# A change to a kernel

A Trainium2 kernel in raw Bass. Each change is traced through the code before it is run; then its result is given, and at the end why.

## The inputs

From the reference program:

~~~python
D_MODEL = 1024
BATCH = 1
SEQ = 1024
DEPTH = 2
DEC_BATCH = 8
DEC_SEQ = 1
PAST_LEN = 2048
PAGE_SIZE = 128
N_EVEN = (DEPTH + 1) // 2
N_ODD = DEPTH // 2
HA = 4
DA = D_MODEL // (4 * HA)
DVA = 2 * DA
HB = 4
DKB = D_MODEL // (2 * HB)
DVB = D_MODEL // (2 * HB)
C_QKV_B = 2 * HB * DKB + HB * DVB
GDN_CONV = 4
GDN_CHUNK = 64
D_CONV = D_MODEL
CONV_W = 31
D_FF = -(-8 * D_MODEL // (3 * 256)) * 256
NUM_BUCKETS = 32
MAX_DISTANCE = 128
QBLOCK = 128
RMS_EPS = 1e-6
LN_EPS = 1e-5
IN_SIZES = (HA * 2 * DA, HA * 2 * DA, HA * DVA, C_QKV_B, HB * DVB, HB, HB)
IN_COLS = sum(IN_SIZES)
IN_SPLITS = tuple(int(s) for s in np.cumsum(IN_SIZES)[:-1])
MIX_OUT = HA * DVA + HB * DVB
kernel_name = 'hybrid_diffattn_gdn_conformer_step'
~~~

The reference program's inputs, by name, type and shape:

~~~text
x_prompt: float32 [1, 1024, 1024]
x_sample: float32 [8, 1, 1024]
cache_attn_k: float32 [1, 160, 128, 4, 128]
cache_attn_v: float32 [1, 160, 128, 4, 128]
page_table: int32 [8, 16]
state_gdn_conv: float32 [1, 8, 3, 1536]
state_gdn_s: float32 [1, 8, 4, 128, 128]
state_conv_buf: float32 [1, 8, 30, 1024]
norm_mix: float32 [2, 1024]
norm_ffn: float32 [2, 1024]
norm_final: float32 [1024]
w_in: float32 [1, 1024, 3592]
w_out: float32 [1, 1024, 1024]
gdn_conv_w: float32 [1, 4, 1536]
gdn_A_log: float32 [1, 4]
gdn_dt_bias: float32 [1, 4]
gdn_norm_w: float32 [1, 128]
lam_q1: float32 [1, 64]
lam_k1: float32 [1, 64]
lam_q2: float32 [1, 64]
lam_k2: float32 [1, 64]
diff_subln_w: float32 [1, 128]
rel_bias: float32 [32, 4]
conv_w_pw1: float32 [1, 1024, 2048]
conv_b_pw1: float32 [1, 2048]
conv_w_dw: float32 [1, 31, 1024]
conv_b_dw: float32 [1, 1024]
conv_ln_g: float32 [1, 1024]
conv_ln_b: float32 [1, 1024]
conv_w_pw2: float32 [1, 1024, 1024]
conv_b_pw2: float32 [1, 1024]
ffn_w_gate: float32 [2, 1024, 2816]
ffn_w_up: float32 [2, 1024, 2816]
ffn_w_down: float32 [2, 2816, 1024]
~~~

## The kernel

This version passes the check below. Parts that the changes do not touch are left out, as marked.

~~~python
import math
from contextlib import ExitStack
import numpy as np
import concourse.bass as bass
from concourse import mybir
F32, I32, U8, F32R = mybir.dt.float32, mybir.dt.int32, mybir.dt.uint8, mybir.dt.float32r
ALU = mybir.AluOpType
ACT = mybir.ActivationFunctionType
AX = mybir.AxisListType
ds = bass.ds
P = 128
D = 1024
KD = D // P
# ... lines 14 to 16 left out
TT = T + B
NCH = 3
CH = TT // NCH
# ... lines 20 to 35 left out
V_MIX0, V_MIX1, V_FFN0, V_FFN1, V_FIN, V_BA, V_BG, V_BDW, V_LG, V_LB, V_BPW2, V_WDW = range(12)
# ... lines 37 to 66 left out
class Chain:
    def __init__(self, eng, sem):
        self.eng, self.sem, self.n, self.i, self.per = eng, sem, 0, None, 0
    def __call__(self, ins):
        ins.then_inc(self.sem, 1)
        self.n += 1
        self.eng.wait_ge(self.sem, self.n if self.i is None else self.i * self.per + self.n)
    def lagged(self, ins):
        ins.then_inc(self.sem, 1)
        self.n += 1
        self.eng.wait_ge(self.sem, self.n - 1 if self.i is None else self.i * self.per + (self.n - 1))
    def settle(self):
        self.eng.wait_ge(self.sem, self.n if self.i is None else self.i * self.per + self.n)
    def enter(self, i, per_round):
        self.i, self.per, self.start = i, per_round, self.n
    def leave(self, rounds):
        assert self.n - self.start == self.per, (self.n - self.start, self.per)
        self.n = self.start + rounds * self.per
        self.i = None
class Marks:
    def __init__(self, sem, **steps):
        self.sem, self.steps = sem, steps
    def wait(self, eng, name, n=1):
        before = list(self.steps)[:list(self.steps).index(name)]
        eng.wait_ge(self.sem, sum(self.steps[x] for x in before) + n)
class Gemm:
    def __init__(self, sems, rounds, last=(2, 5, 8, 11)):
        self.full, self.free = sems["full"], sems["free"]
        self.last = last
        self.per, self.rounds = last[3] + 1, rounds
        self.jobs0 = sems["jobs"]
        sems["jobs"] += self.per * rounds
    def grant(self, eng, parities):
        if self.jobs0 == 0:
            for p in parities:
                eng.sem_inc(self.free[p], 3)
    def wait_bank(self, pe, i, j):
        pe.wait_ge(self.free[j % 2], i * (self.per // 2) + (self.jobs0 // 2 + j // 2 + 1))
    def wait_full(self, eng, i, j):
        eng.wait_ge(self.full, i * self.per + (self.jobs0 + j + 1))
    def wait_read(self, eng, i, j):
        self.wait_pair(eng, i, j, j % 2)
    def wait_pair(self, eng, i, j, parity):
        eng.wait_ge(self.free[parity], i * (self.per // 2) + (self.jobs0 // 2 + j // 2 + 4))
    def wait_all_read(self, eng):
        for p in (0, 1):
            eng.wait_ge(self.free[p], 3 + (self.jobs0 + self.rounds * self.per) // 2)
def build(nc, a, o):
    with ExitStack() as ctx:
        def sb(name, shape, dt=F32):
            return ctx.enter_context(nc.sbuf_tensor(name, shape, dt))
        def sem(name):
            return ctx.enter_context(nc.semaphore(name))
        bank = ctx.enter_context(nc.psum_tensor("bank", [P, 8, 512], F32))
        place = {"res_a": -(-nc.sbuf_base // 32) * 32}
        res_a = sb("res_a", [P, KD, TT])
        res_b = sb("res_b", [P, KD, TT])
# ... lines 124 to 130 left out
        rstd = sb("rstd", [P, NCH, CH])
# ... lines 132 to 138 left out
        vec = sb("vec", [P, KD, NV])
        gcw = sb("gcw", [P, 12, GW])
        gst = sb("gst", [P, 12, B, GW - 1])
        sbias = sb("sbias", [P, 3, H])
        gate0 = sb("gate0", [P, 2, H])
        hw = sb("hw", [P, 2])
        lam = sb("lam", [P, 8])
        pages = sb("pages", [1, P], I32)
        place["aw"] = -(-nc.sbuf_base // 32) * 32
        aw = sb("aw", [P, B, PG, H])
        gnew = sb("gnew", [P, 12, GW - 1 + B])
        wba = sb("wba", [P, KD, 32])
        fold = sb("fold", [P, 2 * H])
        sq = sb("sq", [P, 12, B])
        probs = sb("probs", [P, B, PG, 2 * H])
        state = sb("state", [P, H, P])
        state_flat = state[:].rearrange("p h e -> p (h e)")
        small = sb("small", [P, 512])
        park = nc.dram_tensor("park", (P, KD * TT), F32, kind="Internal")
        vn_rows = nc.dram_tensor("vn_rows", (1, B * H * P), F32, kind="Internal")
        brow = nc.dram_tensor("brow", (P, H, 384), F32, kind="Internal")
        brow_one = nc.dram_tensor("brow_one", (1, H, 384), F32, kind="Internal")
        decay_rows_out = nc.dram_tensor("decay_rows", (NB * H, P), F32, kind="Internal")
        def tiles(n0, n):
            return big[:, n0 * TT:(n0 + n) * TT].rearrange("p (n t) -> p n t", n=n)
        def flat(off, *shape, parts=P):
            n = int(np.prod(shape))
            v = big[0:parts, off:off + n]
            names = "abc"[:len(shape)]
            if len(shape) == 1:
                return v
            return v.rearrange(f"p ({' '.join(names)}) -> p {' '.join(names)}", **{k: s for k, s in zip(names[1:], shape[1:])})
        def vcol(v, k):
            return vec[:, k, v:v + 1]
        xrows = flat(8192, NB, D)
        merge_words = flat(16384, 2 * LEVELS * P).bitcast(I32)
        ROWS = 16384 + 2 * LEVELS * P
        vrows = flat(ROWS, D, parts=NV)
        grows = flat(ROWS + D, CQ, parts=GW)
        srows = flat(ROWS + D + CQ, CQ, parts=B * (GW - 1))
        hot = flat(ROWS + D + 2 * CQ, 384, parts=NBUCKET)
        aw_room = aw[:].rearrange("p b g h -> p (b g h)")
        hots = aw_room[0:NBUCKET, 0:3 * P].rearrange("p (a m) -> p a m", a=3)
        rel = aw_room[0:NBUCKET, 384:384 + H]
        lamv = aw_room[0:DA, 392:396]
# ... lines 184 to 190 stand in the diff
        xt_act = sem("xt_act")
        xt_dve = sem("xt_dve")
        set_mm = sem("set_mm")
        lam_prod = sem("lam_prod")
        set_dve = sem("set_dve")
        lam_exp = sem("lam_exp")
        bias_io = sem("bias_io")
        dve_step, pool_step = sem("dve_step"), sem("pool_step")
        w_in = [sem(f"w_in{s}") for s in range(4)]
        w_rounds = [0, 0]
        n_sq, n_acc = sem("n_sq"), sem("n_acc")
        n_mm = sem("n_mm")
        n_log = sem("n_log")
        n_rstd = sem("n_rstd")
        n_out = sem("n_out")
        LN_EXP = "natural_log_exp_and_others"
        def chunk(c):
            return slice(c * CH, (c + 1) * CH)
        def norm_square(act, nn, c, m, x):
            q = 3 * nn + c
            if m == 0 and q:
                act.wait_ge(n_mm, q)
            elif m == 1 and q:
                act.wait_ge(n_acc, 3 * q)
            elif m >= 2:
                act.wait_ge(n_acc, 3 * q + m - 1)
            s = 2 * min(m, 1)
            act.activation(tmp[:, s:s + 2, :], x[:, 2 * m:2 * m + 2, chunk(c)], ACT.Square).then_inc(n_sq, 1)
        def norm_squares(act, nn, c, x, ready=None):
            for m in range(KD // 2):
                if ready:
                    ready(c, m)
                norm_square(act, nn, c, m, x)
        def norm_add_one(dve, nn, c, m):
            q = 3 * nn + c
            dve.wait_ge(n_sq, 4 * q + m + 1)
            if m >= 2:
                dve.wait_ge(n_acc, 3 * q + m - 1)
            dve.tensor_tensor(tmp[:, 0:2, :], tmp[:, 0:2, :], tmp[:, 2:4, :], ALU.add).then_inc(n_acc, 1)
        def norm_add(dve, nn, c):
            for m in range(1, KD // 2):
                norm_add_one(dve, nn, c, m)
        def norm_mm(pe, nn, c):
            q = 3 * nn + c
            pe.wait_ge(n_acc, 3 * q + 3)
# ... lines 236 to 240 left out
        def norm_root(act, nn, c, eps=1e-6, at=None):
            q = 3 * nn + c
            act.wait_ge(n_mm, q + 1)
            act.activation(rstd[:, c, :], bank[:, 6 + q % 2 if at is None else at, 0:CH], ACT.Ln, scale=1.0 / D, bias=eps).then_inc(n_log, 1)
            act.wait_ge(n_log, q + 1)
            act.activation(rstd[:, c, :], rstd[:, c, :], ACT.Exp, scale=-0.5).then_inc(n_rstd, 1)
        def norm_apply(dve, nn, c, x, out, wv, ks=range(KD)):
            dve.wait_ge(n_rstd, 3 * nn + c + 1)
            for k in ks:
                dve.scalar_tensor_tensor(out[:, k, chunk(c)], x[:, k, chunk(c)], vcol(wv, k), rstd[:, c, :],
                                         ALU.mult, ALU.mult).then_inc(n_out, 1)
        def load_slab(sp, g, i, s, source, before):
            if not isinstance(i, int):
                g.wait_full(sp, i, g.last[s] - g.per)
            elif i:
                g.wait_full(sp, i - 1, g.last[s])
            elif before is not None:
                before.wait_full(sp, before.rounds - 1, before.last[s])
            w = source(i, s)
            sp.dma_start(wring[:, s, 0:w.shape[1], :], w).then_inc(w_in[s], 16)
        def stream(sp, g, source, before, room={}):
            for s in range(4):
                if s in room:
                    room[s]()
                load_slab(sp, g, 0, s, source, before)
            with sp.Fori(1, g.rounds) as i:
                for s in range(4):
                    load_slab(sp, g, i, s, source, before)
        def job(pe, g, i, j, slots, rhs, ready=None):
            g.wait_bank(pe, i, j)
            total, k = sum(n for _, n in slots), 0
            for s, n in slots:
                for kk in range(n):
                    if ready:
                        ready(k)
                    mm = pe.matmul(bank[:, j % 6, 0:CH], wring[:, s, kk, :], rhs(k, j), start=(k == 0), stop=(k == total - 1))
                    k += 1
            mm.then_inc(g.full, 1)
            return mm
        def wait_slab(pe, i, s):
            pe.wait_ge(w_in[s], 16 * (i + w_rounds[1] + 1))
        def cols(w, n):
            return w.rearrange("(k p) n -> p k n", p=P)[:, :, ds(n * P, P)]
        g_sems = {"full": sem("job_full"), "free": [sem("bank_free_even"), sem("bank_free_odd")], "jobs": 0}
        g_att = Gemm(g_sems, 3)
        w_in0 = a["w_in"].rearrange("e k n -> (e k) n")
        blk = ctx.enter_context(nc.Block())
# ... lines 288 to 294 stand in the diff
            for n in range(3):
                rows(n)
            slab(0)
            for n in range(3, NB):
                rows(n)
            for n in range(1, 4):
                slab(n)
            lams = [a[k].rearrange("o (d u) -> (o d) u", u=1) for k in ("lam_q1", "lam_q2", "lam_k1", "lam_k2")]
            rest = [(grows, a["gdn_conv_w"].rearrange("o w d -> (o w) d")),
                    (srows, a["state_gdn_conv"].rearrange("o b w d -> (o b w) d")), (triu[:], a["c_triu"]), (causal[:], a["c_causal"]),
                    (merge_words, a["c_merge"]), (halves[:].rearrange("p a m -> p (a m)"), a["c_halves"]),
                    (hot, a["c_hot"]), (hots.rearrange("p a m -> p (a m)"), a["c_hots"]), (rel, a["rel_bias"]),
                    (pages[:], a["page_table"].rearrange("(o b) g -> o (b g)", o=1)),
                    (gate0[:, 0, :], a["gdn_A_log"].broadcast_to([P, H])), (gate0[:, 1, :], a["gdn_dt_bias"].broadcast_to([P, H])),
                    (hw[:, 0:1], a["diff_subln_w"].rearrange("o (d u) -> (o d) u", u=1)),
                    (hw[:, 1:2], a["gdn_norm_w"].rearrange("o (d u) -> (o d) u", u=1))]
            rest += [(lamv[:, q:q + 1], lams[q]) for q in range(4)]
            assert 16 * len(rest) == CONSTS
            for dst, src in rest:
                sp.dma_start(dst, src).then_inc(const_in, 16)
        CONSTS = 16 * 18
        VECS = 16 * 9
        def setup_act_loads(act):
            act.dma_start(vrows[V_MIX0:V_MIX0 + 2, :], a["norm_mix"]).then_inc(x_in[0], 16)
            act.dma_start(xsrows, a["x_sample"].rearrange("b o d -> (b o) d")).then_inc(vecs_in, 16)
            rows = [(a["norm_ffn"], V_FFN0, 2), (a["norm_final"].rearrange("(o d) -> o d", o=1), V_FIN, 1),
                    (a["conv_b_pw1"].rearrange("o (g d) -> (o g) d", g=2), V_BA, 2), (a["conv_b_dw"], V_BDW, 1),
                    (a["conv_ln_g"], V_LG, 1), (a["conv_ln_b"], V_LB, 1), (a["conv_b_pw2"], V_BPW2, 1),
                    (a["conv_w_dw"].rearrange("o w d -> (o w) d"), V_WDW, CW)]
            for src, r, m in rows:
# ... lines 325 to 332 stand in the diff
            for k in range(KD):
                mm = pe.transpose(bank[:, TURN[n] + k // 4, k % 4 * P:(k % 4 + 1) * P], xrows[:, n, k * P:(k + 1) * P], ident[:, :])
            mm.then_inc(xt_full, 1)
        def token_copy_act(act, n):
            act.wait_ge(xt_full, n + 1)
            act.activation(res_a[:, 0:4, n * P:(n + 1) * P], bank[:, TURN[n], :].rearrange("p (k t) -> p k t", k=4), ACT.Copy).then_inc(xt_act, 1)
        def token_copy_dve(dve, n):
            dve.wait_ge(xt_full, n + 1)
            dve.tensor_copy(res_a[:, 4:8, n * P:(n + 1) * P], bank[:, TURN[n] + 1, :].rearrange("p (k t) -> p k t", k=4)).then_inc(xt_dve, 1)
        def tokens_there(eng, n):
            eng.wait_ge(xt_act, n)
            eng.wait_ge(xt_dve, n)
        def att_dst(i, t, c):
# ... lines 346 to 352 stand in the diff
        x_parked = sem("x_parked")
        ATT_X, ATT_W = 12 * TT, 20 * TT
        att_xh = rounded("att_xh", "big", ATT_X, [P, KD, TT])
        att_xl = rounded("att_xl", "res_a", 0, [P, KD, TT])
        att_wh = [rounded(f"att_wh{u}", "big", ATT_W + u * D, [P, D]) for u in range(2)]
        att_wl = [rounded(f"att_wl{s}", "wring", s * SLAB * P, [P, D]) for s in range(4)]
        att_raw = [wring[:].rearrange("p s k n -> p s (k n)")[:, s, 0:D] for s in range(4)]
        wh_done, w_cut = sem("wh_done"), sem("w_cut")
        xh_done, x_cut = sem("xh_done"), sem("x_cut")
        ATT_UNITS = 8
        def att_cut_high(act, n):
            i, s = n // 4, n % 4
            act.wait_ge(w_in[s], 16 * (i + 1))
            if n >= 6:
                g_att.wait_full(act, (n - 2) // 4, g_att.last[(n - 2) % 4])
            act.activation(att_wh[n % 2][:, :], att_raw[s], ACT.Copy).then_inc(wh_done, 1)
        def att_cut_low(pool, n):
            pool.wait_ge(wh_done, n - 3)
            pool.tensor_tensor(att_wl[n % 4][:, :], att_raw[n % 4], att_wh[n % 2][:, :].bitcast(F32), ALU.subtract).then_inc(w_cut, 1)
        def att_tokens_high(act, c):
            act.activation(att_xh[:, :, chunk(c)], res_b[:, :, chunk(c)], ACT.Copy).then_inc(xh_done, 1)
        def att_tokens_low(dve, c):
            dve.wait_ge(xh_done, c + 1)
            dve.tensor_tensor(att_xl[:, :, chunk(c)], res_b[:, :, chunk(c)], att_xh[:, :, chunk(c)].bitcast(F32), ALU.subtract).then_inc(x_cut, 1)
        def pe_part1(pe):
            g = g_att
            def cut_job(n, c):
                i, s = n // 4, n % 4
                j = NCH * s + c
                if c == 0:
                    pe.wait_ge(w_cut, n - 3)
                if n == 4:
                    pe.wait_ge(x_cut, c + 1)
                g.wait_bank(pe, i, j)
                for k in range(KD):
                    wh_, wl_ = att_wh[n % 2][:, k * P:(k + 1) * P], att_wl[s][:, k * P:(k + 1) * P]
                    xh_, xl_ = att_xh[:, k, chunk(c)], att_xl[:, k, chunk(c)]
                    pe.matmul(bank[:, j % 6, 0:CH], wh_, xh_, start=(k == 0), stop=False)
                    pe.matmul(bank[:, j % 6, 0:CH], wh_, xl_, start=False, stop=False)
                    mm = pe.matmul(bank[:, j % 6, 0:CH], wl_, xh_, start=False, stop=(k == KD - 1))
                mm.then_inc(g.full, 1)
            def small_turns():
                pe.wait_ge(const_in, CONSTS)
                pe.wait_ge(n_log, 2)
                for k in range(12):
                    pe.transpose(bank[:, 7, k * GW:(k + 1) * GW], grows[:, k * P:(k + 1) * P], ident[0:GW, 0:GW])
                R = B * (GW - 1)
                for k in range(12):
                    mm = pe.transpose(bank[:, 7, 64 + k * R:64 + (k + 1) * R], srows[:, k * P:(k + 1) * P], ident[0:R, 0:R])
                mm.then_inc(set_mm, 1)
            def small_products():
                pe.wait_ge(n_log, 3)
                pe.wait_ge(lam_prod, 1)
                pe.wait_ge(ones_set, 1)
                for r in range(3):
                    pe.matmul(bank[:, 6, 448 + r * H:448 + (r + 1) * H], hots[:, r, :], rel, start=True, stop=True)
                pe.matmul(bank[:, 6, 480:482], ones[0:DA, :], lamp, start=True, stop=True)
                pe.matmul(bank[0:H, 6, 0:384], rel, hot, start=True, stop=True).then_inc(set_mm, 1)
            def vector_turns():
                pe.wait_ge(vecs_in, VECS)
                pe.wait_ge(xt_act, 6)
                pe.wait_ge(xt_dve, 6)
                for k in range(KD):
                    pe.transpose(bank[:, 7, k * NV:(k + 1) * NV], vrows[:, k * P:(k + 1) * P], ident[0:NV, 0:NV])
                for k in range(KD):
                    mm = pe.transpose(bank[:, 7, 448 + k * B:448 + (k + 1) * B], xsrows[:, k * P:(k + 1) * P], ident[0:B, 0:B])
                mm.then_inc(set_mm, 1)
            def round_job(c, s):
                if c == 0:
                    wait_slab(pe, 0, s)
                job(pe, g, 0, 4 * c + s, [(s, KD)], lambda k, j: res_b[:, k, chunk(j // 4)],
                    lambda k: pe.wait_ge(n_out, KD * c + k + 1) if s == 0 else None)
            for n in range(3):
                token_turn(pe, n)
            for k in range(KD):
# ... lines 428 to 436 stand in the diff
            token_turn(pe, 5)
            round_job(0, 1)
            token_turn(pe, 6)
            vector_turns()
            round_job(0, 2)
            token_turn(pe, 7)
            pe.wait_ge(set_dve, 2)
            norm_mm(pe, 0, 1)
            round_job(0, 3)
            tokens_there(pe, NB)
            round_job(1, 0)
            norm_mm(pe, 0, 2)
            round_job(1, 1)
            small_turns()
            round_job(1, 2)
            round_job(1, 3)
            small_products()
            for s in range(4):
                round_job(2, s)
            for n in range(4, 4 * g.rounds):
                for c in range(NCH):
                    cut_job(n, c)
            w_rounds[1] += g.rounds
        def act_part1(act):
            act.preload_act_table_set(LN_EXP)
            setup_act_loads(act)
            g_att.grant(act, [0])
            for n in range(3):
# ... lines 465 to 472 stand in the diff
            token_copy_act(act, 6)
            token_copy_act(act, 7)
            norm_root(act, 0, 1)
            tokens_there(act, NB)
# ... lines 477 to 488 stand in the diff
            att_cut_high(act, 5)
            for n in range(4, 4 * g_att.rounds):
                for j in range(NCH * (n % 4), NCH * (n % 4 + 1)):
                    if j % 2 == 0:
                        copy_job(act, n // 4, j, j // NCH, j % NCH)
                if n + 2 < 4 * g_att.rounds:
                    att_cut_high(act, n + 2)
        def dve_part1(dve, step):
            dve.memset(ones[:], 1.0).then_inc(ones_set, 1)
            dve.memset(wba[:], 0.0).then_inc(ones_set, 1)
# ... lines 499 to 511 stand in the diff
            dve.wait_ge(n_out, KD)
            step(dve.tensor_copy(vec[:].rearrange("p k v -> p (k v)"), bank[:, 7, 0:KD * NV]))
            step(dve.tensor_copy(res_a[:, :, T:TT], bank[:, 7, 448:448 + KD * B].rearrange("p (k b) -> p k b", k=KD)))
            dve.sem_inc(set_dve, 1)
            norm_add(dve, 0, 1)
            token_copy_dve(dve, 7)
# ... lines 518 to 525 stand in the diff
                    dve.tensor_copy(merge[:].rearrange("p a l m -> p (a l m)"), merge_words)
                if j == 5:
                    dve.wait_ge(set_mm, 3)
                    dve.tensor_copy(gcw[:].rearrange("p k v -> p (k v)"), bank[:, 7, 0:12 * GW])
                    dve.tensor_copy(gst[:].rearrange("p k b w -> p (k b w)"), bank[:, 7, 64:64 + 12 * B * (GW - 1)])
                if j == 7:
                    dve.wait_ge(set_mm, 4)
                    dve.tensor_copy(sbias[:].rearrange("p r h -> p (r h)"), bank[:, 6, 448:448 + 3 * H])
                    dve.memset(bsb[:, 256:384], NEG)
                    dve.tensor_copy(bsb[:, 0:256], bank[0:H, 6, 0:256])
                    step(dve.tensor_copy(lam[:, 0:2], bank[:, 6, 480:482]))
                    dve.sem_inc(set_dve, 1)
                    dve.wait_ge(x_parked, 16)
                    for c in range(2):
                        att_tokens_low(dve, c)
                if j == 9:
                    att_tokens_low(dve, 2)
            dve.wait_ge(lam_exp, 1)
            step(dve.tensor_tensor(lam[:, 4:5], lam[:, 3:4], lam[:, 2:3], ALU.subtract))
            step(dve.tensor_scalar(lam[:, 5:6], lam[:, 4:5], LAM0, None, ALU.subtract))
            for i in range(1, g_att.rounds):
                for j in range(1, g_att.per, 2):
                    copy_job(dve, i, j, j // NCH, j % NCH)
        def z_slab(sp, n):
            if n < 2:
                g_att.wait_full(sp, g_att.rounds - 1, g_att.last[n])
            else:
                sp.wait_ge(z_full, NCH * (n - 1))
            sp.dma_start(wring[:, n % 2, 0:KD, :], cols(w_in0, 24 + n)).then_inc(z_in[n % 2], 16)
        def sp_part1(sp):
            setup_sp(sp)
            sp.wait_ge(n_out, NCH * KD)
            sp.dma_start(park.ap(), res_a[:].rearrange("p k t -> p (k t)")).then_inc(x_parked, 16)
            source = lambda i, s: cols(w_in0, i * 4 + s)
            for s in range(4):
                g_att.wait_full(sp, 0, 8 + s)
                sp.dma_start(wring[:, s, 0:KD, :], source(1, s)).then_inc(w_in[s], 16)
            for s in range(4):
                g_att.wait_full(sp, 1, g_att.last[s])
                sp.dma_start(wring[:, s, 0:KD, :], source(2, s)).then_inc(w_in[s], 16)
            sp.wait_ge(x_parked, 16)
            for n in range(2):
                z_slab(sp, n)
        def pool_part1(pool, step):
            pool.wait_ge(set_dve, 3)
            pool.dma_start(brow_one.ap().rearrange("q h m -> (q h) m"), bsb).then_inc(bias_io, 16)
# ... lines 572 to 574 left out
            for n in range(4, 4 * g_att.rounds):
# ... lines 576 to 583 left out
        vtok = res_a[:].rearrange("p k t -> p (k t)")[:, 4 * TT:4 * TT + NB * 512].rearrange("p (n e) -> p n e", n=NB)
        skv = flat(16480, 2, 512, parts=B)
        def kv_pe(pe):
            g_att.wait_all_read(pe)
# ... lines 588 to 625 left out
        mix = res_a
# ... lines 627 to 646 left out
        z_in, z_before, z_full, z_read = x_in[0:2], (48, 32), sem("z_full"), sem("z_read")
# ... lines 648 to 677 left out
        def att_pool(pool):
            g_att.wait_full(pool, g_att.rounds - 1, g_att.per - 1)
            pool.dma_start(biasT, bass.AP(tensor=brow, offset=P - 1, ap=[[H * 384 - 1, P], [384, H], [1, 256]])).then_inc(bias_io, 16)
        def att_pe(pe):
# ... lines 682 to 726 left out
            def z_products(f0, f1):
                for f in range(f0, f1):
# ... lines 729 to 734 left out
                    mm = pe.matmul(bank[:, 7, 0:CH], wring[:, n % 2, k, :], res_b[:, k, chunk(c)], start=(k == 0), stop=(k == KD - 1))
# ... lines 736 to 756 left out
        vflat = res_a[:].rearrange("p k t -> p (k t)")
# ... lines 758 to 825 left out
        def att_dve(dve, step):
# ... lines 827 to 858 left out
            def output_norm(h):
                dve.wait_ge(o_root, 2 * h + 2)
                dve.tensor_tensor(osb[h % 2], osb[h % 2], ssq.unsqueeze(2).to_broadcast([P, NB, P]), ALU.mult).then_inc(o_normed, 1)
# ... lines 862 to 902 left out
        l2_buf = [rstd[:].rearrange("p c t -> p (c t)")[:, 0:T], tmp[:].rearrange("p s c -> p (s c)")[:, 0:T]]
# ... lines 904 to 926 left out
        def gdn_in_sp(sp):
# ... lines 928 to 931 left out
            for s in range(4):
# ... lines 933 to 936 left out
                load_slab(sp, g_gdn, 0, s, lambda i, s: cols(w_in0, 12 + s), g_att)
# ... lines 938 to 941 left out
        def gdn_in_pe(pe):
# ... lines 943 to 947 left out
            for c in range(NCH):
                for k in range(KD):
                    q = k % 4
                    mm = pe.matmul(bank[32 * q:32 * (q + 1), (4, 5, 3)[c], 0:CH], wba[:, k, :], res_b[:, k, chunk(c)], start=(k < 4), stop=(k >= 4))
# ... lines 952 to 984 left out
            for J in range(g.per * g.rounds):
# ... lines 986 to 998 left out
                if J == g.per * g.rounds - 1:
# ... lines 1000 to 1003 left out
                pe.wait_ge(g.free[J % 2], g.jobs0 // 2 + J // 2 + (2 if J >= 4 else 1))
                for k in range(KD):
                    mm = pe.matmul(bank[:, J % 4, 0:CH], wring[:, n % 4, k, :], res_b[:, k, chunk(c)], start=(k == 0), stop=(k == KD - 1))
# ... lines 1007 to 1014 left out
        def gdn_in_act(act):
# ... lines 1016 to 1066 left out
            JOBS = g.per * g.rounds
            for J in range(JOBS):
# ... lines 1069 to 1075 left out
                act.activation(raw[:, n % 2, GW - 1 + c * CH:GW - 1 + (c + 1) * CH], bank[:, J % 4, 0:CH], ACT.Copy).then_inc(g.free[J % 2], 1)
# ... lines 1077 to 1111 left out
        def gdn_in_pool(pool):
# ... lines 1113 to 1115 left out
            def query(b):
                if b >= 2:
                    pool.wait_ge(qb_full, b - 1)
                pool.tensor_tensor(diagq[:, b % 2], ident[:].unsqueeze(1).to_broadcast([P, H, P]),
                                   sq[:, 0:H, b:b + 1].to_broadcast([P, H, P]), ALU.mult).then_inc(qb_diag, 1)
# ... lines 1121 to 1168 left out
        def gdn_in_dve(dve, step):
# ... lines 1170 to 1179 left out
            def score(p):
# ... lines 1181 to 1184 left out
                step.lagged(dve.tensor_tensor(ring[:, pp % 4], ring[:, pp % 4], bank[:, 6 + b % 2, :].unsqueeze(1).to_broadcast([P, 2, 512]), ALU.mult))
# ... lines 1186 to 1190 left out
            def gates_in():
                dve.wait_ge(ba_copied, NCH)
                dve.tensor_tensor(bad, ba[:, T:TT].unsqueeze(1).to_broadcast([P, 2 * H, B]),
                                  fold[:].unsqueeze(2).to_broadcast([P, 2 * H, B]), ALU.mult).then_inc(gate_marks.sem, 1)
            def gates_raw():
# ... lines 1196 to 1199 left out
                step(dve.tensor_tensor(ga, graw[:, :, H:2 * H], gate0[:, 1, :].unsqueeze(1).to_broadcast([P, NG, H]), ALU.add))
# ... lines 1201 to 1203 left out
                for m in range(2):
                    last = dve.scalar_tensor_tensor(ov[:, :, :, m], bank[:, 4, 448 + m * 32:448 + (m + 1) * 32].rearrange("p (h b) -> p b h", h=H), DA ** -0.5,
                                                    sbias[:, 2, :].unsqueeze(1).to_broadcast([P, B, H]), ALU.mult, ALU.add)
                last.then_inc(sm_dve_marks.sem, 1)
            def gates_out():
# ... lines 1209 to 1212 left out
                dve.scalar_tensor_tensor(gg, gsp, -1.0, decay_a.unsqueeze(1).to_broadcast([P, NG, H]), ALU.mult, ALU.mult).then_inc(gcol_marks.sem, 1)
# ... lines 1214 to 1223 left out
            def bias_pages():
                zv = zb.rearrange("p (g h m) -> p g h m", g=PG, h=H)
                for m in range(2):
                    dve.tensor_copy(zv[:, 0:PG - 1, :, m], sbias[:, 1, :].unsqueeze(1).to_broadcast([P, PG - 1, H]))
# ... lines 1228 to 1246 left out
            step(dve.scalar_tensor_tensor(pflat.rearrange("p (b x) -> p b x", b=B), pflat.rearrange("p (b x) -> p b x", b=B), DA ** -0.5,
                                          zb.unsqueeze(1).to_broadcast([P, B, PG * 2 * H]), ALU.mult, ALU.add))
# ... lines 1249 to 1275 left out
        def sm_subtract(dve, step):
            sm_pe_marks.wait(dve, "sm_bmax", 1)
            step(dve.tensor_copy(bmx, bank[:, 7, 320:320 + X]))
            mb = bmx.rearrange("p (b x) -> p b x", b=B).unsqueeze(2).to_broadcast([P, B, PG, 2 * H])
# ... lines 1280 to 1284 left out
        def sm_scale(dve, step):
# ... lines 1286 to 1291 left out
            step(dve.tensor_tensor(probs[:], probs[:], coef.rearrange("p (b x) -> p b x", b=B).unsqueeze(2).to_broadcast([P, B, PG, 2 * H]), ALU.mult))
# ... lines 1293 to 1296 left out
        def sample_taps(dve, step):
            dve.wait_ge(gnew_in, 12)
            e = tiles(0, 12)[:, :, T:TT]
            for q in range(GW):
                src = gst[:, :, :, q] if q < GW - 1 else gnew[:, :, GW - 1:GW - 1 + B]
                w = gcw[:, :, q:q + 1].to_broadcast([P, 12, B])
# ... lines 1303 to 1308 left out
        rb = res_b[:].rearrange("p k t -> p (k t)")
# ... lines 1310 to 1315 left out
        rstd_flat = rstd[:].rearrange("p c t -> p (c t)")
# ... lines 1317 to 1356 left out
        def chunk_sp(sp):
# ... lines 1358 to 1362 left out
            def slab(n):
                if n >= 4:
                    sp.wait_ge(w_in[n % 4], 16 * (g_att.rounds + g_gdn.rounds + 1))
# ... lines 1366 to 1398 left out
        def chunk_pool(pool):
            def identity(c):
                if c >= 2:
                    pool.wait_ge(x_full[c % 2], xs(c - 2, NL - 1))
                pool.tensor_copy(inv[c % 2], ident[:].unsqueeze(1).to_broadcast([P, H, P])).then_inc(inv_id, 1)
# ... lines 1404 to 1410 left out
            g_gdn.wait_full(pool, 0, g_gdn.rounds * g_gdn.per - 1)
# ... lines 1412 to 1491 left out
        x, xn = res_b, res_a
# ... lines 1493 to 1506 left out
        def x_back_sp(sp, c):
# ... lines 1508 to 1513 left out
            sp.dma_start(res_b[:, :, chunk(c)], src[:, :, chunk(c)]).then_inc(x_back, 16)
# ... lines 1515 to 1724 left out
        def chunk_act(act):
# ... lines 1726 to 1784 left out
            def outputs_out(c):
# ... lines 1786 to 1788 left out
                act.activation(res_a[:, H:2 * H, c * P:(c + 1) * P], b4(6), ACT.Copy).then_inc(oc_copied, 1)
# ... lines 1790 to 1838 left out
        def chunk_dve(dve, step):
# ... lines 1840 to 1870 left out
            def merge_into(out, src, lv, odd):
                m = merge[:, odd, lv, :].rearrange("p (n two s) -> p n two s", two=2, s=1 << lv)[:, :, odd, :]
                return dve.copy_predicated(halves_of(out, lv, odd), m.unsqueeze(1).to_broadcast([P, H, P >> (lv + 1), 1 << lv]), halves_of(src, lv, odd))
# ... lines 1874 to 1988 left out
        def out_read(eng, J):
            g_out.wait_read(eng, J // 12, J % 12)
        def out_pe(pe):
            def job_out(J):
# ... lines 1993 to 2002 left out
                pe.wait_ge(g_out.free[J % 2], g_out.jobs0 // 2 + J // 2 + (2 if J >= 4 else 1))
# ... lines 2004 to 2078 left out
        def out_act(act, f, cut):
# ... lines 2080 to 2114 left out
            norm_root(act, f.nn, 0)
            stream_high(act, f, 0)
            norm_squares(act, f.nn, 1, x, ready)
            norm_root(act, f.nn, 1)
# ... lines 2119 to 2123 left out
        def out_dve(dve, step):
            def add(J):
# ... lines 2126 to 2129 left out
                dve.tensor_tensor(d, d, bank[:, J % 4, 0:CH], ALU.add).then_inc(g_out.free[J % 2], 1)
# ... lines 2131 to 2190 left out
            norm_add(dve, f0.nn, 0)
# ... lines 2192 to 2221 left out
            norm_apply(dve, f0.nn, 0, x, x_scaled, V_FFN0)
            stream_low(dve, f0, 0)
            norm_add(dve, f0.nn, 1)
# ... lines 2225 to 2227 left out
            norm_apply(dve, f0.nn, 1, x, x_scaled, V_FFN0)
# ... lines 2229 to 2232 left out
            norm_add(dve, f0.nn, 2)
# ... lines 2234 to 2238 left out
        xh = rounded("xh", "res_a", 0, [P, KD, TT])
# ... lines 2240 to 2287 left out
        full, free = g_sems["full"], g_sems["free"]
        FIRST_JOB = g_sems["jobs"]
        def lin(i, per, c):
            if isinstance(i, tuple):
                return i[0] * (2 * per) + (per * i[1] + c)
            return i * per + c
# ... lines 2294 to 2305 left out
        def wait_job(eng, p, i, o):
            eng.wait_ge(full, lin(i, 12, off(p, i) + o + 1))
        def wait_job_read(eng, p, i, o):
            J = off(p, i) + o
            eng.wait_ge(free[J % 2], lin(i, 6, J // 2 + 4))
        def wait_reads_before(eng, p, i, o, parity):
            eng.wait_ge(free[parity], lin(i, 6, (off(p, i) + o) // 2 + 3))
        def wait_job_bank(pe, p, i, o):
            J = off(p, i) + o
            pe.wait_ge(free[J % 2], lin(i, 6, J // 2 + 2))
# ... lines 2316 to 2341 left out
        def sum_mm(pe, nn, c):
            q = nq(nn, c)
            pe.wait_ge(n_acc, 3 * q + 3)
            pe.wait_ge(n_out, KD * (q - 1))
# ... lines 2346 to 2348 left out
        def root(act, nn, c, eps=1e-6):
            q = nq(nn, c)
            act.wait_ge(n_mm, q + 1)
            act.activation(rstd[:, c, :], norm_bank(nn, c), ACT.Ln, scale=1.0 / D, bias=eps).then_inc(n_log, 1)
            act.wait_ge(n_log, q + 1)
            act.activation(norm_bank(nn, c), rstd[:, c, :], ACT.Exp, scale=-0.5).then_inc(n_rstd, 1)
        def apply(dve, nn, c, src, dst, wv, ks=range(KD)):
            dve.wait_ge(n_rstd, nq(nn, c) + 1)
            for k in ks:
                dve.scalar_tensor_tensor(dst[:, k, :], src[:, k, :], vcol(wv, k), norm_bank(nn, c), ALU.mult, ALU.mult).then_inc(n_out, 1)
# ... lines 2359 to 2361 left out
        def high_norm(act, kind, c, s, nn):
            for v in range(2):
                high(act, s, v, n_out, KD * nq(nn, c) + HK * (v + 1))
        def low(eng, kind, c, s, vs=(0, 1)):
            for v in vs:
                eng.wait_ge(xh_done, stream_count(kind, c) + v + 1)
                eng.wait_ge(x_cut, stream_count(kind, c) + v)
                eng.tensor_tensor(xl[:, HK * v:HK * (v + 1), chunk(s)], x_scaled[:, HK * v:HK * (v + 1), chunk(s)],
# ... lines 2370 to 2374 left out
        def late_sp(sp):
# ... lines 2376 to 2390 left out
            def body(p, i):
# ... lines 2392 to 2394 left out
                elif i:
# ... lines 2396 to 2449 left out
        def late_pe(pe):
# ... lines 2451 to 2473 left out
            def pw1(c):
                for x in range(2 * KD):
                    s, J = PW1_UNIT[c] + x, PW1_JOB[c] + x
                    pe.wait_ge(w_cut, ATT_UNITS + s + 1)
                    pe.wait_ge(free[J % 2], J // 2 + 2)
# ... lines 2479 to 2481 left out
            def pw2(c):
                for n in range(KD):
                    s, J = PW2_UNIT[c] + n, PW2_JOB[c] + n
                    pe.wait_ge(w_cut, ATT_UNITS + s + 1)
                    pe.wait_ge(free[J % 2], J // 2 + 2)
                    columns_job(pe, J, s, CONV_SLOT[c], halves_cut(pe, 2, c) if n == 0 else None)
            def history(u):
                pe.wait_ge(hist_in, 32)
                pe.wait_ge(n_out, KD * NCH * 2)
# ... lines 2491 to 2494 left out
            def mean(c):
                q = nq(3, c)
                pe.wait_ge(mean_summed, (KD - 1) * (c + 1))
                pe.wait_ge(n_out, KD * (q - 1))
# ... lines 2499 to 2502 left out
            def last_rows():
                pe.wait_ge(n_out, KD * (nq(4, 1) + 1))
                J = PW1_JOB[2] + 2 * KD - 1
                pe.wait_ge(free[J % 2], J // 2 + 4)
# ... lines 2507 to 2509 left out
            def rows_out(n):
                if n == 0:
                    pe.wait_ge(n_out, KD * (nq(5, 1) + 1))
# ... lines 2513 to 2515 left out
                for k in range(KD):
                    pe.wait_ge(n_out, KD * nq(5, (n * P + P - 1) // CH) + k + 1)
# ... lines 2518 to 2611 left out
        def late_act(act):
            def cut_at(s, per=0, i=0, where=None):
                act.wait_ge(raw_in[s % WQ], lin(i, per, 16 * (s // WQ + 1)))
# ... lines 2615 to 2617 left out
            def silu(p, i, t, o):
# ... lines 2619 to 2621 left out
                act.activation(gates_tmp[:, t, :], job_bank(off(p, i) + o), ACT.Silu).then_inc(free[0], 1)
# ... lines 2623 to 2645 left out
            def gate(c, n):
                J = PW1_JOB[c] + 2 * n
                act.wait_ge(full, J + 1)
                act.wait_ge(free[0], J // 2 + 3)
                act.wait_ge(free[1], J // 2 + (3 if n < 2 else 2))
                act.activation(gates_tmp[:, n % 2, :], job_bank(J), ACT.Sigmoid, bias=vcol(V_BG, n)).then_inc(free[0], 1)
# ... lines 2652 to 2663 left out
            def pw2(c):
# ... lines 2665 to 2667 left out
                act.wait_ge(free[(PW2_JOB[c] + KD - 1) % 2], (PW2_JOB[c] + KD - 1) // 2 + 4)
                act.wait_ge(free[(PW2_JOB[c] + KD - 2) % 2], (PW2_JOB[c] + KD - 2) // 2 + 4)
# ... lines 2670 to 2678 left out
            def swish(c):
                d = conv_columns(c)
                for k in range(KD):
                    act.wait_ge(n_out, KD * nq(3, c) + k + 1)
                    act.activation(d[:, k, :], d[:, k, :], ACT.Silu, bias=vcol(V_LB, k)).then_inc(ln_silu, 1)
# ... lines 2684 to 2829 left out
        def late_pool(pool):
# ... lines 2831 to 2846 left out
            def mean_sum(c, pairs):
                cs = x_scaled[:, :, chunk(CONV_SLOT[c])]
                for m in pairs:
                    pool.wait_ge(pair_conv, KD // 2 * c + m + 1)
                    for n in (2 * m, 2 * m + 1):
                        if n:
# ... lines 2853 to 2855 left out
                            elif c:
# ... lines 2857 to 2892 left out
        def late_dve(dve, step):
            acc = [bank[:, 4, :], bank[:, 5, :]]
            def hidden(p, i, t, o):
# ... lines 2896 to 2901 left out
                dve.tensor_tensor(hl[:, :], d, hh[:, :].bitcast(F32), ALU.subtract).then_inc(free[1], 1)
            def add(p, i, n, o=2):
# ... lines 2904 to 2907 left out
                dve.tensor_tensor(d, d, job_bank(J), ALU.add).then_inc(free[J % 2], 1)
# ... lines 2909 to 2924 left out
            def conv(count):
                for r in range(min(count, NTAPS - tap[1])):
# ... lines 2927 to 2932 left out
                    if q == 0:
                        step.lagged(dve.tensor_scalar(s, src, col, vcol(V_BDW, k), ALU.mult, ALU.add))
# ... lines 2935 to 2943 left out
            def glu_job(c, n):
                J = PW1_JOB[c] + 2 * n + 1
                dve.wait_ge(full, J + 1)
                dve.wait_ge(free[0], J // 2 + 4)
                dve.scalar_tensor_tensor(glu[:, n, HIST:GC], job_bank(J), vcol(V_BA, n), gates_tmp[:, n % 2, :], ALU.add, ALU.mult).then_inc(free[1], 1)
            def glu_read(n, c):
                J = PW1_JOB[c] + 2 * n + 1
                dve.wait_ge(free[1], J // 2 + 4)
            def pw1(c):
# ... lines 2953 to 2959 left out
                for n in range(KD):
# ... lines 2961 to 2963 left out
                    elif c and n == 3:
                        apply(dve, 4, c - 1, x[:, :, chunk(c - 1)], x_scaled[:, :, chunk(SLOT[c + 2])], V_FFN1)
                    elif n and n < KD - 1:
# ... lines 2967 to 2969 left out
                if c == 2:
# ... lines 2971 to 2973 left out
                    step(dve.tensor_tensor(cs, glu[:, :, HIST + TP:GC], vec[:, :, V_WDW + HIST].unsqueeze(2).to_broadcast([P, KD, B]), ALU.mult))
                    step(dve.tensor_tensor(cs, cs, ssum8, ALU.add))
                    step(dve.tensor_tensor(cs, cs, vec[:, :, V_BDW].unsqueeze(2).to_broadcast([P, KD, B]), ALU.add))
            def pw2(c):
                for n in range(KD):
# ... lines 2979 to 2981 left out
                    dve.scalar_tensor_tensor(d, job_bank(J), vcol(V_BPW2, n), d, ALU.add, ALU.add).then_inc(free[J % 2], 1)
# ... lines 2983 to 3002 left out
            def history():
                dve.wait_ge(hist_copied, 4)
                wd = vec[:, :, V_WDW:V_WDW + HIST].unsqueeze(2).to_broadcast([P, KD, B, HIST])
# ... lines 3006 to 3092 left out
            for k in range(KD):
                dve.scalar_tensor_tensor(x_scaled[:, k, CH:CH + Y_OLD], x[:, k, 2 * CH - Y_OLD:2 * CH], vcol(V_FIN, k),
# ... lines 3095 to 3124 left out
        def final_pe(pe):
# ... lines 3126 to 3134 left out
            for e in range(2):
                pe.wait_ge(free[e], 3 + NJOBS // 2)
            pe.wait_ge(n_log, q + 1)
            for k in range(KD):
                pe.wait_ge(n_out, KD * q + k + 1)
# ... lines 3140 to 3261 left out
~~~

## The check

Each version is built for the chip and then run in the instruction-level simulator with its race detector on. The run must end, and the outputs must be finite and agree with the reference within bounds. A version can fail by a data race, a semaphore race, a deadlock, NaN or inf, wrong values, a read of memory that it has not written, or a refusal by the build. The simulator fills memory that was never written with NaN and refuses most reads of bytes that still belong to an earlier tile. The race detector takes semaphore waits and drains, with what follows from them, as order. Queue order serves between TensorE's matmuls and transposes, except in the row-tile case below; on another engine it does not order a compute instruction's write after an earlier compute instruction's read, whatever the distance. It also counts as data races, when nothing orders them, two engines on one PSUM bank and 32-partition quadrant, reads included; two matmuls from different row tiles of one tiling mode into one bank and quadrant; and two Pool instructions in which different Q7 cores both read or both write the same 16 partitions, the cores being counted from each operand's start partition. A wait on an engine's compute instruction covers its earlier compute instructions. Most reads of SBUF or PSUM bytes last written under another tensor's name are refused, padding included.

## Change 1, to the kernel above

~~~diff
--- before.py
+++ after.py
@@ -184,7 +184,8 @@
         lamp = aw_room[0:DA, 396:398]
         xsrows = probs[:].rearrange("p b g x -> p (b g x)")[0:B, :]
         bsb = small[0:H, 0:384]
-        x_in = [sem("x_in0"), sem("x_in1"), sem("x_in2")]
+        x_in = [sem("x_in0"), sem("x_in1"), sem("x_in2"), sem("x_in3")]
+        first_scaled = sem("first_scaled")
         vecs_in, const_in = sem("vecs_in"), sem("const_in")
         ones_set = sem("ones_set")
         xt_full = sem("xt_full")
@@ -288,7 +289,7 @@
         def setup_sp(sp):
             xp = a["x_prompt"].rearrange("o (n p) d -> p (o n) d", p=P)
             def rows(n):
-                sp.dma_start(xrows[:, n, :], xp[:, n, :]).then_inc(x_in[0 if n == 0 else 1 if n < 3 else 2], 16)
+                sp.dma_start(xrows[:, n, :], xp[:, n, :]).then_inc(x_in[0 if n == 0 else 1 if n < 3 else 2 if n == 3 else 3], 16)
             def slab(s):
                 sp.dma_start(wring[:, s, 0:KD, :], cols(w_in0, s)).then_inc(w_in[s], 16)
             sp.dma_start(ident[:], a["c_ident"]).then_inc(x_in[0], 16)
@@ -325,8 +326,8 @@
                 act.dma_start(vrows[r:r + m, :], src).then_inc(vecs_in, 16)
         TURN = [0, 2, 4, 4, 4, 6, 4, 4]
         def token_turn(pe, n):
-            if n in (0, 1, 3):
-                pe.wait_ge(x_in[(0, 1, None, 2)[n]], (48, 32, None, 80)[n])
+            if n in (0, 1, 3, 4):
+                pe.wait_ge(x_in[(0, 1, None, 2, 3)[n]], (48, 32, None, 16, 64)[n])
             if n >= 3:
                 pe.wait_ge(xt_act, 4 if n == 5 else n)
                 pe.wait_ge(xt_dve, 4 if n == 5 else n)
@@ -346,7 +347,9 @@
             return big[:, ds(i * (4 * TT) + (t * TT + c * CH), CH)]
         def copy_job(eng, i, j, t, c):
             g_att.wait_full(eng, i, j)
-            if j % 2 == 0:
+            if i == 0 and c == 0:
+                eng.tensor_tensor(att_dst(i, t, c), bank[:, j % 6, 0:CH], rstd[:, 0, :], ALU.mult).then_inc(g_att.free[j % 2], 1)
+            elif j % 2 == 0:
                 eng.activation(att_dst(i, t, c), bank[:, j % 6, 0:CH], ACT.Copy).then_inc(g_att.free[0], 1)
             else:
                 eng.tensor_copy(att_dst(i, t, c), bank[:, j % 6, 0:CH]).then_inc(g_att.free[1], 1)
@@ -428,9 +431,9 @@
                 mm = pe.transpose(bank[:, 7, k * 2:k * 2 + 2], vrows[V_MIX0:V_MIX0 + 2, k * P:(k + 1) * P], ident[0:2, 0:2])
             mm.then_inc(set_mm, 1)
             pe.wait_ge(ones_set, 1)
+            round_job(0, 0)
+            token_turn(pe, 3)
             norm_mm(pe, 0, 0)
-            token_turn(pe, 3)
-            round_job(0, 0)
             token_turn(pe, 4)
             pe.wait_ge(n_log, 1)
             pe.wait_ge(set_dve, 1)
@@ -465,8 +468,9 @@
                 token_copy_act(act, n)
             tokens_there(act, 3)
             norm_squares(act, 0, 0, res_a)
+            token_copy_act(act, 3)
             norm_root(act, 0, 0)
-            for n in range(3, 6):
+            for n in range(4, 6):
                 token_copy_act(act, n)
             tokens_there(act, 6)
             norm_squares(act, 0, 1, res_a)
@@ -477,12 +481,13 @@
             act.wait_ge(set_dve, 2)
             norm_squares(act, 0, 2, res_a)
             norm_root(act, 0, 2)
-            for j in range(0, g_att.per, 2):
+            for j in range(4, g_att.per, 2):
                 copy_job(act, 0, j, j % 4, j // 4)
                 if j == 8:
                     act.wait_ge(set_dve, 3)
                     act.activation(lam[:, 2:4], lam[:, 0:2], ACT.Exp).then_inc(lam_exp, 1)
                     act.wait_ge(n_out, NCH * KD)
+                    act.wait_ge(first_scaled, 1)
                     for c in range(NCH):
                         att_tokens_high(act, c)
                     att_cut_high(act, 4)
@@ -499,13 +504,14 @@
             g_att.grant(dve, [1])
             for n in range(3):
                 token_copy_dve(dve, n)
-            norm_add_one(dve, 0, 0, 1)
             dve.wait_ge(set_mm, 1)
             step(dve.tensor_copy(vec[:, :, V_MIX0:V_MIX0 + 2], bank[:, 7, 0:2 * KD].rearrange("p (k v) -> p k v", k=KD)))
             dve.sem_inc(set_dve, 1)
-            norm_add_one(dve, 0, 0, 2)
-            norm_add_one(dve, 0, 0, 3)
-            norm_apply(dve, 0, 0, res_a, res_b, V_MIX0)
+            tokens_there(dve, 3)
+            for k in range(KD):
+                dve.tensor_scalar(res_b[:, k, chunk(0)], res_a[:, k, chunk(0)], vcol(V_MIX0, k), None, ALU.mult).then_inc(n_out, 1)
+                if k % 2 and k < KD - 1:
+                    norm_add_one(dve, 0, 0, k // 2 + 1)
             for n in range(3, 7):
                 token_copy_dve(dve, n)
             dve.wait_ge(set_mm, 2)
@@ -518,8 +524,11 @@
             norm_apply(dve, 0, 1, res_a, res_b, V_MIX0)
             norm_add(dve, 0, 2)
             norm_apply(dve, 0, 2, res_a, res_b, V_MIX0)
-            for j in range(1, g_att.per, 2):
+            for j in (0, 1, 2, 3, 5, 7, 9, 11):
                 copy_job(dve, 0, j, j % 4, j // 4)
+                if j == 3:
+                    dve.tensor_tensor(res_b[:, :, chunk(0)], res_b[:, :, chunk(0)], rstd[:, 0, :].unsqueeze(1).to_broadcast([P, KD, CH]),
+                                      ALU.mult).then_inc(first_scaled, 1)
                 if j == 1:
                     dve.wait_ge(const_in, CONSTS)
                     dve.tensor_tensor(lamp, lamv[:, 0:2], lamv[:, 2:4], ALU.mult).then_inc(lam_prod, 1)
~~~

### Trace

1. The hunks, in order.
   - a) `x_in` gains a fourth semaphore, and `first_scaled` is new.
   - b) `rows(n)`: n = 3 counts on `x_in[2]`, n = 4 to 7 on `x_in[3]`.
   - c) `token_turn` waits 16 for n = 3 and 64 for n = 4.
   - d) `copy_job`: in round 0, chunk 0 becomes a multiply by `rstd[:, 0, :]`, still incrementing `g_att.free[j % 2]`.
   - e) PE: `round_job(0, 0)` and `token_turn(pe, 3)` now precede `norm_mm(pe, 0, 0)`.
   - f) ACT: `token_copy_act(act, 3)` moves before `norm_root(act, 0, 0)`.
   - g) ACT: the copies of round 0 start at j = 4, and a `first_scaled` wait is added.
   - h) DVE: chunk 0 of `res_b` gets x times the weight, interleaved with the square sums.
   - i) DVE: it copies j = 0, 1, 2, 3, 5, 7, 9, 11 and scales `res_b` chunk 0 in place after j = 3.

2. Hunks a to c. `x_in[2]` receives one DMA of 16 and `x_in[3]` four, so 64. Waits are for full totals. `z_in` takes `x_in[0:2]` with `(48, 32)`: `x_in[0]` still gets row 0, ident and `norm_mix`, 48; `x_in[1]` gets rows 1 and 2, 32. Counts agree. Turns 5 to 7 follow turn 4 on PE and inherit its wait.

3. Hunk h: are `res_a`, `vec` and `res_b` ready? CH = 1032 / 3 = 344, so chunk 0 needs tokens 0 to 343, which turns 0 to 2 (384 columns) supply. `tokens_there(dve, 3)` covers both engines' copies. `vec` columns 0 and 1 come through `step`, which waits for its own write. `n_out` reaches 8 as before, so later `KD * c` totals hold. SBUF operands and a `[P, 1]` scalar suit VectorE.

4. Could hunks e, f and h wait in a circle? PE job 0 waits `n_out` 1 to 8. DVE gives 1 and 2, then `norm_add_one` m = 1 needs `n_sq` 2, which ACT issues after `tokens_there(act, 3)`; m = 2 needs `n_sq` 3, for which ACT waits `n_acc` 1. This alternation continues to `n_acc` 3. PE then runs turn 3, needing only `xt` 3, and ACT copies it before waiting for `n_mm`. Then `norm_mm` 0 runs. No cycle. Job 0 writes bank 0, which turn 0 used. DVE's `tokens_there` before its `n_out` increments orders the ACT and DVE reads of banks 0 to 5 ahead of it.

5. Does the reordered work reach a live bank? Turn 3 uses banks 4 and 5, used by turn 2 and freed by `xt` 3. `norm_mm` 0 uses bank 6; turn 5, also bank 6, comes after `pe.wait_ge(n_log, 1)`. Jobs 1, 2, 3 use banks 1, 2, 3. These close.

6. Hunk i, the in-place scale. Does PE still read `res_b` chunk 0? `copy_job(dve, 0, 3, 3, 0)` waits `full` 4, so jobs 0 to 3 have completed. PE had waited on `n_out` 8 before job 0's last product, so the same chain covers DVE's own earlier writes. `rstd` chunk 0 has its exponential behind `n_rstd` 1; DVE waited on 2 in `norm_apply(dve, 0, 1, ...)`. ACT's `att_tokens_high` waits for `first_scaled`, so it sees scaled data. The broadcast of `[P, CH]` over KD gives matching shapes.

7. Arithmetic: the weight product contracted over channels, then multiplied per token by `rstd`, equals normalising first. `rstd[:, 0, :]` holds the same value on all partitions if the left-out lines 236 to 240 multiply by `ones`, as the replicated use in `norm_apply` implies. Values agree.

8. Hunks d, g and i: who increments `free[0]` now? The grant gives 3 from ACT. Then DVE increments it for j = 0 and j = 2, and ACT for j = 4, 6, 8, 10. `wait_bank` with `i = 0`, `jobs0 = 0` asks for `j // 2 + 1`: job 0 wants 1, job 2 wants 2, job 4 wants 3, job 6 wants 4, job 8 wants 5. Job 6 writes bank 6 % 6 = 0, so its 4 must mean that job 0's result in bank 0 has been copied. Can ACT's j = 4 supply that fourth count first?

9. ACT's path to j = 4: `act.wait_ge(set_dve, 2)`, squares of chunk 2, `norm_root(act, 0, 2)`, then `g_att.wait_full(act, 0, 4)`, which is `full` 5. `set_dve` 2 comes from DVE before any job copy. PE issues job 4 in `round_job(1, 0)` before `norm_mm(pe, 0, 2)`, so `full` 5 is already near when ACT finishes the root. Nothing in that path waits for DVE's j = 0 copy.

10. DVE's path to j = 0: `norm_apply(dve, 0, 2, ...)` first waits `n_rstd` 3, the very increment at the end of ACT's `norm_root(act, 0, 2)`, then issues eight products, and only then `copy_job(dve, 0, 0, 0, 0)`. ACT goes straight to j = 4 after the root. So the natural schedule has `free[0]` = 3 + 1 = 4 from ACT's j = 4, with bank 0 still unread. PE's job 6, waiting for 4, is admitted by the wrong increment. `small_turns` before it waits `const_in` and `n_log` 2, neither of which follows the DVE copy.

11. Could another order close this? `full` orders PE's output to the readers, not the readers to each other. `set_dve` 3 and `first_scaled` are waited on by ACT only after j = 8. `free[1]` is touched by DVE alone in round 0, so job 7's wait of 4 means DVE's j = 1, which follows j = 0 on DVE; but that comes after job 6. The suspicion stands: the wait for 4 can be met by ACT's j = 4 or DVE's j = 0, unordered. Job 8 (bank 2, wanting 5) has the same ambiguity.

12. Remaining: j = 8's `lam` block still waits `set_dve` 3, given by DVE at j = 7, and job 7 precedes it. No deadlock appears.

13. Ranking. The two-engine count on `free[0]` is ambiguous on every schedule. Its consequence, PE's job 6 overwriting bank 0 beside DVE's read of job 0, is a data race; only whether wrong values follow depends on timing, such as that of `const_in`. The forecast is a semaphore race on `free[0]`, with the bank 0 data race the nearest alternative.

Verdict before the run: it fails with a semaphore race (chance of passing: 4 in 100).

### Result

The version failed with a semaphore race.

~~~text
SemaphoreRace: PE (I-2519) waits for semaphore $129 bank_free_even >= 4, which can be met by Activation (I-17101) (incremented it to 4) and also by DVE (I-20863) (incremented it to 5), DVE (I-20870) (incremented it to 6): on hardware the wait may pass after either.
~~~

## Trying a fix

Steps 8 to 11 found this fault. PE I-2519, waiting for `bank_free_even` >= 4, is job 6; Activation I-17101 is the j = 4 copy, and DVE I-20863 and I-20870 are j = 0 and j = 2. ACT's first even copy must follow both DVE ones.

~~~diff
--- before.py
+++ after.py
@@ -482,4 +482,5 @@
             norm_squares(act, 0, 2, res_a)
             norm_root(act, 0, 2)
+            act.wait_ge(g_att.free[0], 5)
             for j in range(4, g_att.per, 2):
                 copy_job(act, 0, j, j % 4, j // 4)
~~~

The grant gives 3 and DVE's j = 0 and j = 2 bring `free[0]` to 5, so only they can meet the new wait. ACT's increments then follow as 6 to 9, and PE's waits for 4 and 5 mean banks 0 and 2. DVE needs `full` 1 to 3, `const_in` and `n_rstd` 3, all available without ACT's j = 4, so no circle appears. A fault elsewhere in the reordered setup, hidden until now, is the remaining risk. Chance of passing: 87 in 100.

The patched version passed the check.

The pass confirms that ordering ACT's j = 4 after DVE's j = 0 and j = 2 removes the race on `bank_free_even`, and that no second fault showed in the simulator; the patched version was not run on a chip. The patch cures the fault. It gives up the overlap of ACT's j = 4 with DVE's first copies, including DVE's wait for `const_in` after j = 1. No other printed place needs mending.

## Why change 1 failed

The rule, from the message and the settled reading of a wait for at least a count: an increment that the wait does not count, and that is large enough to stand in for one that it counts, is safe only when it is ordered after the wait or after the increments that it counts. Before the change ACT made all of round 0's even copies, so its program order supplied that order.

A chip could be harmed (not run): job 6 may write bank 0 during or before DVE's read. The Trainium skill's PSUM page measures such overlap as an error with wrong data.

The trace in hindsight. The forecast was right. Steps 8 to 10 decided it, and they hold: the wait of 4 for job 6, the copies split over two engines, and ACT reaching j = 4 before DVE's j = 0. Step 4 says that turn 3 needs only `xt` 3, but `token_turn` also waits for `x_in[2]` to reach 16; that comes from a DMA behind no wait in `setup_sp`, so no circle follows. Step 7 rested on left-out lines, which it said; the patched version keeps that arithmetic and its values agreed in the simulator. Step 13's bank 0 data race was not reported; the patched version does not have it, because 4 then means j = 0. The like doubt on job 8 in step 11 closes too, because 5 then means j = 2.

To carry over. When a change moves some of the increments of one counting semaphore to a second engine, recount each wait by asking whether the other engine's later increments can arrive first and stand in for the one that was meant.
